# A change to a kernel

A Trainium2 kernel in Tile. Each change is traced through the code before it is run; then its result is given, and at the end why.

## The inputs

From the reference program:

~~~python
D_MODEL = 1024
BATCH = 1
SEQ = 2048
DEPTH = 1
DEC_BATCH = 8
DEC_SEQ = 16
PAST_LEN = 512
CHUNK = 64
D_MIX = 2 * D_MODEL
HEAD_DIM = 64
D_A = 3 * D_MIX // 8
H_A = D_A // HEAD_DIM
R_W = 64
R_A = 64
GN_EPS = 64e-5
D_B = 3 * D_MIX // 8
H_B = D_B // HEAD_DIM
N_GROUPS = 2
HPG = H_B // N_GROUPS
D_STATE = 128
CONV_W = 4
CONV_DIM = D_B + 2 * N_GROUPS * D_STATE
D_C = D_MIX - D_A - D_B
H_C = D_C // HEAD_DIM
SB_BLOCK = 128
W_SHIFT = 3 * D_A + R_W + R_A
O1 = W_SHIFT
O2 = O1 + D_A
O3 = O2 + D_B
O4 = O3 + CONV_DIM
O5 = O4 + H_B
O6 = O5 + D_C
O7 = O6 + D_C
O8 = O7 + D_C
N_IN = O8 + D_C
IN_SPLITS = (O1, O2, O3, O4, O5, O6, O7, O8)
kernel_name = 'hybrid_rwkv7_mamba2_stickbreaking_stream_step'
_first_inputs = setup_inputs
_narrow_inputs = setup_inputs
~~~

The reference program's inputs, by name, type and shape:

~~~text
x_prompt: float32 [1, 2048, 1024]
x_sample: float32 [8, 16, 1024]
state_rwkv: float32 [1, 8, 12, 64, 64]
state_rwkv_shift: float32 [1, 8, 1, 2432]
state_ssm: float32 [1, 8, 12, 64, 128]
state_conv: float32 [1, 8, 3, 1280]
cache_sb_k: float32 [1, 8, 8, 512, 64]
cache_sb_v: float32 [1, 8, 8, 512, 64]
norm_w: float32 [1, 1024]
w_in: float32 [1, 1024, 7308]
w_out: float32 [1, 2048, 1024]
rwkv_mu: float32 [1, 2432]
rwkv_w0: float32 [1, 768]
rwkv_w2: float32 [1, 64, 768]
rwkv_a0: float32 [1, 768]
rwkv_a2: float32 [1, 64, 768]
rwkv_k_k: float32 [1, 768]
rwkv_k_a: float32 [1, 768]
rwkv_r_k: float32 [1, 12, 64]
rwkv_ln_w: float32 [1, 768]
rwkv_ln_b: float32 [1, 768]
ssm_conv_w: float32 [1, 4, 1280]
ssm_conv_b: float32 [1, 1280]
ssm_dt_bias: float32 [1, 12]
ssm_A_log: float32 [1, 12]
ssm_D: float32 [1, 12]
ssm_norm_w: float32 [1, 768]
sb_q_norm_w: float32 [1, 64]
sb_k_norm_w: float32 [1, 64]
~~~

## The kernel

This version passes the check below. Parts that the changes do not touch are left out, as marked.

~~~python
import math
from contextlib import ExitStack
import concourse.bass as bass
import concourse.tile as tile
from concourse import mybir
F32 = mybir.dt.float32
F32R = mybir.dt.float32r
BF16 = mybir.dt.bfloat16
I32 = mybir.dt.int32
AF = mybir.ActivationFunctionType
ALU = mybir.AluOpType
AX = mybir.AxisListType
PSUM = bass.MemoryType.PSUM
DRAM = bass.MemoryType.DRAM
D = 1024
SEQ = 2048
NS = 8
LS = 16
PAST = 512
NTOK = SEQ + NS * LS
WSH = 2432
C_R, C_K, C_V, C_LO, C_G = 0, 768, 1536, 2304, 2432
C_Z, C_X, C_DT = 3200, 3968, 5248
C_Q, C_SK, C_SV, C_SG = 5260, 5772, 6284, 6796
KAPPA = math.exp(-0.5)
NEG = -1.0e30
V_MU, V_W0, V_A0, V_KK, V_KA, V_RK, V_LNW, V_LNB = 0, 19, 25, 31, 37, 43, 49, 55
V_CW, V_CB, V_NW, V_SNW, V_QW, V_N = 61, 101, 111, 119, 125, 126
class Unit:
    def __init__(self, g, c0, n):
        self.c0, self.n = c0, n
        self.np = max(0, min(n, g.np - c0))
        self.s = self.np < n
        self.ncp = self.np // 64
        self.nch = n // 64
        self.tag = "s" if self.np == 0 else ""
class Group:
    def __init__(self, p0, np_, sample, pieces, units):
        self.p0, self.np, self.s = p0, np_, sample
        self.n = np_ + (NS * LS if sample else 0)
        self.nt = self.n // 128
        self.tiles = [(128 * i, p0 + 128 * i if 128 * i < np_ else None) for i in range(self.nt)]
        cut = lambda sizes: [Unit(self, sum(sizes[:i]), m) for i, m in enumerate(sizes)]
        self.pieces, self.units = cut(pieces), cut(units)
        self.pn = max(pieces)
    def tok(self, c):
        return self.p0 + c if c < self.np else SEQ + c - self.np
    def segs(self, c0, n):
        r = []
        if c0 < self.np:
            r.append((c0, min(n, self.np - c0), self.tok(c0)))
        if c0 + n > self.np:
            a = max(c0, self.np)
            r.append((a, c0 + n - a, self.tok(a)))
        return r
GROUPS = [
# ... lines 57 to 61 left out
UN = 256
class Plan:
    LAG = {"T": {"T": 0.11}, "S": {"S": 0.143, "T": 0.283, "V": 0.131, "G": 0.159}, "V": {"V": 0.127, "T": 0.233, "G": 0.155},
           "G": {"G": 0.11, "S": 0.488, "T": 0.151, "V": 0.074}, "Y": {}}
    BANK = (1 << 512) - 1
    AHEAD, WINDOW = ("pd", "pg"), 200
    OTHER = {"T": 0.197, "S": 0.12, "V": 0.128, "G": 0.07, "Y": 0.91}
    def __init__(self, tc):
        self.tc, self.on, self.ops, self.masks = tc, False, [], {}
        self.report = None
        self.old = set()
    def engine(self, e, eng):
        plan = self
        class Engine:
            def __getattr__(self, nm):
                f = getattr(eng, nm)
                def call(*a, **k):
                    return plan.take(e, nm, f, a, k) if plan.on else f(*a, **k)
                setattr(self, nm, call)
                return call
        return Engine()
    def take(self, e, nm, f, a, k):
        outs = [k[x] for x in ("out", "accum_out") if k.get(x) is not None]
        ins = [x for y, x in k.items() if y not in ("out", "accum_out") and hasattr(x, "tensor")]
        aps = [x for x in a if hasattr(x, "tensor")]
        if "out" not in k:
            outs.append(aps.pop(0))
        self.ops.append((e, nm, f, a, k, outs, ins + aps))
# ... lines 90 to 131 left out
    def dma(out, in_):
        n = math.prod(out.shape) * 4
        return n, min(out.ap[-1][1] if out.ap[-1][0] == 1 else 1, in_.ap[-1][1] if in_.ap[-1][0] == 1 else 1) * 4
    def emit(self):
        self.on = False
# ... lines 137 to 140 left out
        rings, tiles, touched = {}, {}, {}
# ... lines 142 to 206 left out
        def add(l, a, b):
            l[a:b] = [v + 1 for v in l[a:b]]
# ... lines 209 to 235 left out
        after = {}
        banks = [{x.name for x in op[5] + op[6] if x.space == PSUM} for op in ops]
        bank = {}
# ... lines 239 to 320 left out
        for i in seq:
            e, nm, f, a, k = ops[i][:5]
            r = f(*a, **k).ins
            if e in prev:
                self.tc.add_manual_dep(r, prev[e], NOSYNC, reason="order of the engine")
            for j in after[i] + list(begins[i]):
                if eng[j] != e:
                    self.tc.add_manual_dep(r, ins[j], NOSYNC, reason="order of the buffers")
            ins[i] = prev[e] = r.name
        return max(clock.values())
NOSYNC = mybir.DependencyInfo(mybir.DependencyClass.NoSync, mybir.DependencyReason.DATA)
def build(tc, nc, A, O):
    ctx = ExitStack()
    with ctx:
        _build(ctx, tc, nc, A, O)
def _build(ctx, tc, nc, A, O):
    plan = Plan(tc)
    V, S, G, T, Y = (plan.engine(e, x) for e, x in zip("VSGTY", (nc.vector, nc.scalar, nc.gpsimd, nc.tensor, nc.sync)))
    cp = ctx.enter_context(tc.tile_pool(name="const", bufs=1))
    ph = ExitStack()
    cp1 = ph.enter_context(tc.tile_pool(name="const1", bufs=1))
    wp = ph.enter_context(tc.tile_pool(name="w", bufs=2))
    sp = ph.enter_context(tc.tile_pool(name="small", bufs=2))
    spool = ph.enter_context(tc.tile_pool(name="sb", bufs=1))
    hp = ph.enter_context(tc.tile_pool(name="h", bufs=1))
    first = ExitStack()
    hps = first.enter_context(tc.tile_pool(name="hs", bufs=1))
    pp = ph.enter_context(tc.tile_pool(name="psum", bufs=2, space=PSUM))
    dr = ctx.enter_context(tc.tile_pool(name="scratch", bufs=1, space=DRAM))
    def pd(cols=512):
        return pp.tile([128, 512], F32, name="pd", tag="pd", bufs=3)
    def pg():
        return pp.tile([128, 512], F32, name="pg", tag="pg", bufs=3)
    def pz():
        return pp.tile([128, 512], F32, name="pz", tag="pz", bufs=1)
    def py():
        return pp.tile([128, 512], F32, name="py", tag="py", bufs=1)
    def mm(out, lhsT, rhs, start=True, stop=True):
        T.matmul(out, lhsT, rhs, start=start, stop=stop, skip_group_check=True)
    def f32(ap):
        return ap.bitcast(F32)
    def const(shape, name, dt=F32, pool=cp1):
        return pool.tile(shape, dt, name=name)
    ident = const([128, 128], "ident", pool=cp)
    G.memset(ident, 1.0)
    G.affine_select(out=ident, in_=ident, pattern=[[-1, 128]], compare_op=ALU.is_equal, fill=0.0,
                    base=0, channel_multiplier=1)
    identb = const([128, 128], "identb", BF16, cp)
    V.tensor_copy(identb, ident)
    def trn(out, in_):
        k = in_.shape[0]
        T.transpose(out, in_, ident[0:k, 0:k])
# ... lines 373 to 375 left out
    G.affine_select(out=bd3, in_=bd3, pattern=[[-16, 8], [0, 16]], compare_op=ALU.is_ge, fill=0.0,
                    base=0, channel_multiplier=1)
    G.affine_select(out=bd3, in_=bd3, pattern=[[16, 8], [0, 16]], compare_op=ALU.is_ge, fill=0.0,
                    base=15, channel_multiplier=-1)
    tri = const([128, 128], "tri")
    G.memset(tri, 1.0)
    G.affine_select(out=tri, in_=tri, pattern=[[1, 128]], compare_op=ALU.is_ge, fill=0.0,
                    base=0, channel_multiplier=-1)
    tris = const([128, 128], "tris")
    G.memset(tris, 1.0)
    G.affine_select(out=tris, in_=tris, pattern=[[-1, 128]], compare_op=ALU.is_ge, fill=0.0,
                    base=-1, channel_multiplier=1)
# ... lines 388 to 425 left out
    def row(v0, n, ap):
        Y.dma_start(vrow[v0:v0 + n, :], ap)
# ... lines 428 to 441 left out
    def vc(i):
        return vec[:, i:i + 1]
# ... lines 444 to 449 left out
    def vh(i):
        return vech[:, i:i + 1]
# ... lines 452 to 480 left out
    oT = O["dbg"] if "dbg" in O else dr.tile([16, 128, NTOK], F32, name="oT")
    qS = dr.tile([4, 128, 4, 2, 512], F32, name="qS")
    kS = dr.tile([4, 128, 4, 2, 512], F32, name="kS")
    qkS = [dr.tile([128, 4, 128], F32, name=f"qk{i}S") for i in range(2)]
    vS = dr.tile([1 + NTOK, 512], F32, name="vS")
    vdS = dr.tile([SEQ, 8, 2, 64], F32, name="vdS")
    acS = dr.tile([12, NTOK], F32, name="acS")
    gS = dr.tile([4, 128, NTOK], F32, name="gS")
    yS = dr.tile([NTOK, D], F32, name="yS")
# ... lines 490 to 493 left out
    def xrows(p0):
        return xp[p0:p0 + 128, :] if p0 is not None else xs
    stg = tc.tile_pool(name="setup", bufs=1)
    with stg as st:
        a = st.tile([128, 2, 128], F32, name="a")
# ... lines 499 to 505 left out
        b = st.tile([120, 2, 128], F32, name="b")
# ... lines 507 to 513 left out
    def small_rsqrt(ss, n, scale, eps, tag):
        m = sp.tile([128, n], F32, name="rq_m", tag=tag + "m")
        y = sp.tile([128, n], F32, name="rq_y", tag=tag + "y")
        t = sp.tile([128, n], F32, name="rq_t", tag=tag + "t")
        V.tensor_scalar(m, ss, scale, eps, ALU.mult, ALU.add)
        V.tensor_scalar(y.bitcast(I32), m.bitcast(I32), -0.5, 1597463007.0, ALU.mult, ALU.add)
        for _ in range(3):
            V.tensor_tensor(t, y, y, ALU.mult)
            V.scalar_tensor_tensor(t, t, -0.5, m, ALU.mult, ALU.mult)
            V.scalar_tensor_tensor(y, t, 1.5, y, ALU.add, ALU.mult)
        return y
    def split(raw, hi, lo, eng_hi=None, eng_lo=None):
        (eng_hi or S.copy)(hi, raw)
        (eng_lo or V).tensor_tensor(lo, raw, f32(hi), ALU.subtract)
    def wtile(n):
        return [wp.tile([128, 536], F32 if nm == "wraw" else F32R, name=nm, tag=nm, bufs=4 if nm == "wraw" else 5)[:, 0:n]
                for nm in ("wraw", "whi", "wlo")]
    def tw(n):
        return wp.tile([128, 536], F32, name="tw", tag="tw", bufs=4)[:, 0:n]
    def wsplit(raw, hi, lo, eng):
        S.copy(hi, raw)
        eng.tensor_tensor(lo, raw, f32(hi), ALU.subtract)
        return hi, lo
    def wload(cols):
        res = []
        for half in range(2):
            raw, hi, lo = wtile(512)
            Y.dma_start(raw.rearrange("p (k c) -> p k c", c=128),
                        win[512 * half:512 * half + 512, cols:cols + 128].rearrange("(k p) c -> p k c", p=128))
            res.append([x.rearrange("p (k c) -> p k c", c=128) for x in wsplit(raw, hi, lo, G)])
        return res
# ... lines 545 to 557 left out
    def dense_t(h, w, c, n):
        hh, hl = h
        p = pd()
        for k in range(8):
            wh, wl = w[k // 4]
            mm(p[:, :n], wh[:, k % 4, :], hh[:, k, c:c + n], start=k == 0, stop=False)
            mm(p[:, :n], wh[:, k % 4, :], hl[:, k, c:c + n], start=False, stop=False)
            mm(p[:, :n], wl[:, k % 4, :], hh[:, k, c:c + n], start=False, stop=k == 7)
        return p
    def dense_n(h, w, c):
        hh, hl = h
        n, ws = w
        p = pd()
        for k in range(8):
            wh, wl = ws[k // 2]
            mm(p[:, :n], hh[:, k, c:c + 128], wh[:, k % 2, :], start=k == 0, stop=False)
            mm(p[:, :n], hh[:, k, c:c + 128], wl[:, k % 2, :], start=False, stop=False)
            mm(p[:, :n], hl[:, k, c:c + 128], wh[:, k % 2, :], start=False, stop=k == 7)
        return p
# ... lines 577 to 605 left out
    def xhalf(p0, q):
        x = spool.tile([128, 512], F32, name="sraw", tag="sraw", bufs=2)
        Y.dma_start(x, xrows(p0)[:, 512 * q:512 * q + 512])
        return x
    def h_scale(tiles, xs=None):
        n = len(tiles)
        ss = sp.tile([128, 2, 5], F32, name="hss", tag="hss")
        for i, (c, p0) in enumerate(tiles):
            for q in range(2):
                x = xs[i][q] if xs else xhalf(p0, q)
                S.activation(tw(512) if xs else x, x, AF.Square, accum_out=ss[:, q, i:i + 1])
        s1 = sp.tile([128, 5], F32, name="hs1", tag="hs1")
        V.tensor_tensor(s1[:, 0:n], ss[:, 0, 0:n], ss[:, 1, 0:n], ALU.add)
        r = small_rsqrt(s1[:, 0:n], n, 1.0 / D, 1e-6, "h")
        return [r[:, i:i + 1] for i in range(n)]
    def stage_h(g, rs, xs=None):
        h = [hp.tile([128, 8, 640], F32R, name=x, tag=x)[:, :, 0:g.n] for x in ("hh", "hl")]
# ... lines 623 to 634 left out
    def sb_piece(g, h, kind, j):
        c0 = {"q": C_Q, "k": C_SK, "v": C_SV}[kind]
# ... lines 637 to 640 left out
        for b in range(0, g.nt, 2):
            tl = g.tiles[b:b + 2]
            nt = len(tl)
            raw = spool.tile([128, 512], F32, name="sraw", tag="sraw", bufs=2).rearrange("p (i c) -> p i c", i=2)
# ... lines 645 to 650 left out
            if kind != "v":
                s4 = tw(256 * nt).rearrange("p (t d) -> p t d", d=64)
                G.tensor_tensor(s4, r4, r4, ALU.mult)
                ss = sp.tile([128, 8], F32, name="sss", tag="sss")
# ... lines 655 to 703 left out
    def sb_gate(g, h, j):
        w = wload(C_SG + 128 * j)
        for u in g.pieces:
            p = dense_t(h, w, u.c0, u.n)
            o = tw(u.n)
            silu2(o[:, :u.n], p[:, :u.n], u.n)
            for c, n, t in g.segs(u.c0, u.n):
                Y.dma_start(gS[j, :, t:t + n], o[:, c - u.c0:c - u.c0 + n])
    def silu2(out, p, n):
        s = tw(n)
        S.activation(s[:, :n], p, AF.Tanh, scale=0.5)
        V.scalar_tensor_tensor(out, s[:, :n], 1.0, p, ALU.add, ALU.mult)
    def w2load(pr):
        raw = wp.tile([128, 256], F32, name="w2l", bufs=1)
        hi = wp.tile([128, 256], F32R, name="w2h", bufs=1)
        lo = wp.tile([128, 256], F32R, name="w2o", bufs=1)
        for i, nm in enumerate(("rwkv_w2", "rwkv_a2")):
            Y.dma_start(raw[:, 128 * i:128 * i + 128],
                        A[nm][0, :, 128 * pr:128 * pr + 128].unsqueeze(0).to_broadcast([2, 64, 128]))
        return wsplit(raw, hi, lo, V)
    def shift(g, pool, p, u_, blk, us):
        n, np_ = u_.n, u_.np
        u = tw(n + 12)
        t = tw(n)
        if np_:
            G.tensor_copy(u[:, 0:1], carU[:, blk:blk + 1])
# ... lines 730 to 741 left out
    NSCR = 2
    NCH = 10
    dA = [dr.tile([NCH * 8192 + 4096], F32, name=f"dA{i}") for i in range(NSCR)]
    dD = [[dr.tile([NCH * 8192 + 4096], F32, name=f"dD{i}{x}") for x in range(2)] for i in range(NSCR)]
    def diag_view(flat, c0, n, i):
        a = flat[8192 * c0 + 1040 * i:8192 * (c0 + n) + 1040 * i].rearrange("(b x) -> b x", x=4096)[:, 0:1024]
        return a.rearrange("b (s t) -> b s t", t=64)[:, :, 0:16]
    def chunk_view(flat, c0, n):
        return flat[8192 * c0:8192 * (c0 + n)].rearrange("(c p t) -> p c t", p=128, t=64)
    def rwkv_pre(g, h, pool):
        w = wload(C_LO)
        ws = pool.tile([128, g.n], F32R, name="ws", tag="ws", bufs=1)
        as_ = pool.tile([128, g.n], F32R, name="as", tag="as", bufs=1)
        for u in g.pieces:
            n = u.n
            c = slice(u.c0, u.c0 + n)
            p = dense_t(h, w, u.c0, n)
            us = tw(n)
            shift(g, pool, p, u, 18, us)
            th = tw(n)[0:64]
            S.activation(th, us[0:64], AF.Tanh)
            V.tensor_copy(ws[0:64, c], th)
            V.tensor_tensor(ws[64:128, c], th, f32(ws[0:64, c]), ALU.subtract)
            V.tensor_copy(as_[64:128, c], us[64:128])
            V.tensor_tensor(as_[0:64, c], us[64:128], f32(as_[64:128, c]), ALU.subtract)
        return ws, as_
    def rwkv_dense(g, h, pr, pool, nms, D):
        for nm in nms:
            c0 = {"k": C_K, "r": C_R, "v": C_V, "g": C_G}[nm]
            w = wload(c0 + 128 * pr)
            if nm == "v":
                full = pool.tile([128, g.n + 128], F32, name="usv", tag="usv", bufs=2)
# ... lines 774 to 777 left out
            else:
                D[nm] = o = pool.tile([128, g.n], F32, name="us" + nm, tag="us" + nm, bufs=2 if nm == "k" else 1)
# ... lines 780 to 786 left out
    def rwkv_prep(g, u, d, D, lo, pr, pool, NB, w2):
        n, np_, nch, ncp = u.n, u.np, u.nch, u.ncp
# ... lines 789 to 793 left out
        NT = 1
        def tmp(nm):
            return pool.tile([128, UN], F32, name=nm, tag=nm, bufs=NT)
# ... lines 797 to 802 left out
        r2 = sp.tile([128, 4], F32, name="r2", tag="r2")
        V.tensor_scalar(r2[:, 0:2 * nw], p[:, 0:2 * nw], 1e-24, None, ALU.max)
        V.reciprocal(r2[:, 0:2 * nw], r2[:, 0:2 * nw])
        rb = pool.tile([128, 2, 2, 64], F32, name="rb", tag="rb", bufs=NT)
# ... lines 807 to 827 left out
        EL = ELS = ELl = None
        if np_:
            EL = pool.tile([128, UN // 64, 65], F32, name="EL", tag="EL", bufs=NT)
            G.memset(EL[:, :, 0:1], 1.0)
            S.activation(EL[:, 0:ncp, 1:65], c[:, :np_].rearrange("p (c t) -> p c t", t=64), AF.Exp, scale=-KAPPA / 2)
            ELl = pool.tile([128, UN // 64], F32, name="ELl", tag="ELl", bufs=NB)
            G.tensor_copy(ELl[:, 0:ncp], EL[:, 0:ncp, 64])
        if u.s:
            ELS = pool.tile([128, 8, 17], F32, name="ELS", tag="ELS", bufs=1)
            G.memset(ELS[:, :, 0:1], 1.0)
            S.activation(ELS[:, :, 1:17], c[:, np_:n].rearrange("p (b t) -> p b t", t=16), AF.Exp, scale=-KAPPA / 2)
        EN = c
# ... lines 840 to 845 left out
        ST = pool.tile([128, nch, 2, 128], F32, name="ST", tag="ST" + u.tag, bufs=nb)
        BK = pool.tile([128, nch, 128], F32, name="BK", tag="BK", bufs=NT)
# ... lines 848 to 867 left out
        GB = pool.tile([128, nch, 128], F32, name="GB", tag="GB" + u.tag, bufs=nb)
# ... lines 869 to 871 left out
        for c_ in range(m):
# ... lines 873 to 875 left out
        for h in range(2):
            o, q_ = slice(64 * h, 64 * h + 64), slice(64 - 64 * h, 128 - 64 * h)
            p3 = p[h][:, 0:128 * m].rearrange("p (c t) -> p c t", t=128)
            mb = lambda x: mk[x].unsqueeze(1).to_broadcast([64, m, 128])
            V.tensor_tensor(GB[o, 0:m, :], p3[o], mb(o), ALU.mult)
            V.tensor_tensor(ST[q_, 0:m, h, :], p3[q_], mb(q_), ALU.mult)
        BKn = pool.tile([128, nch, 128], F32, name="BKn", tag="BKn" + u.tag, bufs=nb)
        RV = pool.tile([128, nch, 2, 64], F32, name="RV", tag="RV" + u.tag, bufs=nb)
        p = pg()
        for c_ in range(m):
            trn(p[:, 128 * c_:128 * c_ + 128], BK[:, c_, :])
        S.copy(BKn, p[:, 0:128 * m].rearrange("p (c k) -> p c k", k=128))
        for c0 in range(0, nch + 1, 4):
            m = min(4, nch + 1 - c0)
            p = pg()
            for c_ in range(m):
                trn(p[:, 128 * c_:128 * c_ + 128], v_f[:, 64 * (c0 + c_):64 * (c0 + c_) + 128])
            p3 = p[:, 0:128 * m].rearrange("p (c k) -> p c k", k=128)
            e = min(m, nch - c0)
            if e > 0:
                S.copy(RV[64:128, c0:c0 + e, 0, :], p3[64:128, 0:e, 0:64])
            f = 1 if c0 == 0 else 0
            S.copy(RV[0:64, c0 + f - 1:c0 + m - 1, 1, :], p3[0:64, f:m, 64:128])
        rk = q
        V.scalar_tensor_tensor(rk[:, :n], r_s, vh(V_RK + pr), km[:, :n], ALU.mult, ALU.mult)
        p = pg()
        mm(p[:, :n], ob, rk[:, :n])
        bo = pool.tile([128, n], F32, name="bo", tag="bo" + u.tag, bufs=nb)
        V.tensor_tensor(bo, p[:, :n], v_s, ALU.mult)
        d.update(EL=ELl, ELS=ELS, ST=ST, GB=GB, BKn=BKn, RV=RV, bo=bo)
    def rwkv_inv(g, uds, ix, pool):
        da, dd = dA[ix], dD[ix]
        c0, n = uds[0][0].c0 // 64, sum(u.nch for u, _ in uds)
        nb = 1
        for u, d in uds:
            Y.dma_start(chunk_view(da, u.c0 // 64, u.nch), d["GB"][:, 0:u.nch, 0:64])
        P = 8 * n
        AT = pool.tile([P, 16, 16], F32, name="AT", tag="AT", bufs=nb)
        DN = pool.tile([P, 16, 16], F32, name="DN", tag="DN", bufs=nb)
        DX = pool.tile([P, 16, 16], F32, name="DX", tag="DX", bufs=nb)
        for i in range(4):
            Y.dma_start(AT[2 * n * i:2 * n * i + 2 * n], diag_view(da, c0, n, i))
        G.memset(DN, 0.0)
        G.memset(DN.rearrange("p a b -> p (a b)")[:, 0:256:17], 1.0)
        V.tensor_copy(DN[:, 1, 0:1], AT[:, 0, 1:2])
        for i in range(2, 16):
            pr_ = pool.tile([P, 15, 15], F32, name="fs", tag="fs", bufs=1)
            V.tensor_tensor(pr_[:, 0:i, 0:i], AT[:, 0:i, i].unsqueeze(1).to_broadcast([P, i, i]),
                            DN[:, 0:i, 0:i].rearrange("p j c -> p c j"), ALU.mult)
            V.reduce_sum(DN[:, i, 0:i], pr_[:, 0:i, 0:i], axis=AX.X)
        V.tensor_copy(DX, DN.rearrange("p a b -> p b a"))
        for src, dst in ((DN, dd[0]), (DX, dd[1])):
            for i in range(4):
                Y.dma_start(diag_view(dst, c0, n, i), src[2 * n * i:2 * n * i + 2 * n])
        for u, d in uds:
            Dt = pool.tile([128, u.nch, 64], F32, name="Dt", tag="Dt" + u.tag, bufs=1 if u.tag else 2)
            Y.dma_start(Dt, chunk_view(dd[1], u.c0 // 64, u.nch))
            if u.s:
                d["T"] = Dt
                continue
            Dn = pool.tile([128, u.nch, 64], F32, name="Dn", tag="Dn", bufs=2)
            Y.dma_start(Dn, chunk_view(dd[0], u.c0 // 64, u.nch))
            V.tensor_tensor(d["GB"][:, :, 0:64], d["GB"][:, :, 0:64],
                            offd.unsqueeze(1).to_broadcast([128, u.nch, 64]), ALU.mult)
            d.update(Dn=Dn, Dt=Dt)
    def rwkv_inv2(u, d, pool, NB):
        if u.s:
            return
        GB, Dn, Dt = d["GB"], d["Dn"], d["Dt"]
        nq = u.nch
        U = Dn
        p = pg()
        for c_ in range(nq):
            for h in range(2):
                o = slice(64 * h, 64 * h + 64)
                mm(p[o, 64 * c_:64 * c_ + 64], GB[o, c_, 0:64], Dn[o, c_, :])
        S.copy(U, p[:, 0:64 * nq].rearrange("p (c t) -> p c t", t=64))
        Tt = pool.tile([128, nq, 64], F32, name="Tt", tag="Tt", bufs=NB)
        R = Dt
        for k in range(3):
            p = pg()
            for c_ in range(nq):
                for h in range(2):
                    o = slice(64 * h, 64 * h + 64)
                    mm(p[o, 64 * c_:64 * c_ + 64], U[o, c_, :], R[o, c_, :])
            V.tensor_tensor(Tt, p[:, 0:64 * nq].rearrange("p (c t) -> p c t", t=64), Dt, ALU.add)
            R = Tt
        d["T"] = Tt
    def rwkv_chain(u, d, pr, pool, S0T, prv, nxt):
        ST, GB, BKn, RV, EL, ELS, Tt = (d[x] for x in ("ST", "GB", "BKn", "RV", "EL", "ELS", "T"))
        Ysb = pool.tile([128, UN // 64, 64], F32, name="Ysb", tag="Ysb", bufs=2)
        hs = (slice(0, 64), slice(64, 128))
        if u.np and prv is None:
            for h in range(2):
                G.tensor_copy(RV[hs[h], 0, h, :], Spp[hs[h], pr, :])
        Sn = None
        if u.s:
            Sn = S0T
            SM = pool.tile([128, 4, 128], F32, name="SM", tag="s0r", bufs=1)
            G.memset(SM, 0.0)
        yp = py()
        for c_ in range(u.nch):
            smp = c_ >= u.ncp
            cs = c_ - u.ncp
            yc = slice(64 * c_, 64 * c_ + 64)
            zp = pz()
            if smp:
                for h in range(2):
                    G.memset(RV[hs[h], c_, h, :], 0.0)
                    for x in range(2):
                        for b in range(4):
                            t_ = slice(64 * x + 16 * b, 64 * x + 16 * b + 16)
                            G.tensor_copy(SM[hs[h], b, t_], ST[hs[h], c_, h, t_])
            for h in range(2):
                o = hs[h]
                mm(zp[o, 0:64], ST[:, c_, h, 0:64], RV[:, c_, h, :], True, not smp)
                if smp:
                    for b in range(4):
                        mm(zp[o, 0:64], SM[o, b, 0:64], S0T[o, 4 * cs + b, :], False, b == 3)
            Z = pool.tile([128, 64], F32, name="Z", tag="Z", bufs=3)
            S.copy(Z, zp[:, 0:64])
            for h in range(2):
                o = hs[h]
                mm(yp[o, yc], ST[:, c_, h, 64:128], RV[:, c_, h, :], True, False)
                if smp:
                    for b in range(4):
                        mm(yp[o, yc], SM[o, b, 64:128], S0T[o, 4 * cs + b, :], False, False)
            up = zp[:, 128:384]
            if not smp:
                for h in range(2):
                    mm(up[hs[h], 0:64], ident[hs[h], hs[h]], RV[hs[h], c_, h, :], False, False)
            for h in range(2):
                mm(zp[hs[h], 64:128], Tt[hs[h], c_, :], Z[hs[h], :], False, True)
            for h in range(2):
                S.copy(RV[hs[h], c_, h, :], zp[hs[h], 64:128])
            if not smp:
                for h in range(2):
                    mm(up[hs[h], 0:64], BKn[:, c_, 64 * h:64 * h + 64], RV[:, c_, h, :], False, True)
                for h in range(2):
                    if c_ < u.ncp - 1:
                        dst = RV[hs[h], c_ + 1, h, :]
                    else:
                        dst = nxt["RV"][hs[h], 0, h, :] if nxt else Spp[hs[h], pr, :]
                    V.tensor_scalar(dst, up[hs[h], 0:64], EL[hs[h], c_:c_ + 1], None, ALU.mult)
            else:
                for h in range(2):
                    rvm = tw(256).rearrange("p (b v) -> p b v", v=64)
                    V.tensor_tensor(rvm, RV[:, c_, h, :].unsqueeze(1).to_broadcast([128, 4, 64]),
                                    rm4.unsqueeze(2).to_broadcast([128, 4, 64]), ALU.mult)
                    mm(up[hs[h], 0:256], BKn[:, c_, 64 * h:64 * h + 64], rvm.rearrange("p b v -> p (b v)"), False, True)
                sl = slice(4 * cs, 4 * cs + 4)
                u3 = up[:, 0:256].rearrange("p (b v) -> p b v", v=64)
                V.tensor_tensor(Sn[:, sl, :], u3, S0T[:, sl, :], ALU.add)
                V.tensor_tensor(Sn[:, sl, :], Sn[:, sl, :], ELS[:, sl, 16:17].to_broadcast([128, 4, 64]), ALU.mult)
            for h in range(2):
                mm(yp[hs[h], yc], GB[hs[h], c_, 64:128], RV[hs[h], c_, h, :], False, True)
        S.copy(Ysb[:, 0:u.nch, :], yp[:, 0:u.n].rearrange("p (c v) -> p c v", v=64))
        return Ysb, Sn
    def rwkv_out(g, u, d, gate, pr, Ysb, pool):
        n, m = u.n, u.nch
        y3 = Ysb[:, 0:m, :]
        mean = sp.tile([128, 6], F32, name="gmean", tag="gmean")
        V.reduce_sum(mean[:, 0:m], y3, axis=AX.X)
        V.tensor_scalar(mean[:, 0:m], mean[:, 0:m], 1.0 / 64, None, ALU.mult)
        V.tensor_tensor(y3, y3, mean[:, 0:m].unsqueeze(2).to_broadcast([128, m, 64]), ALU.subtract)
        sq = pool.tile([128, UN], F32, name="ysq", tag="oo", bufs=1 if g.s else 2)
        s3 = sq[:, 0:n].rearrange("p (c v) -> p c v", v=64)
        G.tensor_tensor(s3, y3, y3, ALU.mult)
        var = sp.tile([128, 6], F32, name="gvar", tag="gvar")
        V.reduce_sum(var[:, 0:m], s3, axis=AX.X)
        rs = small_rsqrt(var[:, 0:m], m, 1.0 / 64, 64e-5, "g")
        V.tensor_tensor(y3, y3, rs.unsqueeze(2).to_broadcast([128, m, 64]), ALU.mult)
        p = py()
        for c_ in range(m):
            for o in (slice(0, 64), slice(64, 128)):
                mm(p[o, 64 * c_:64 * c_ + 64], Ysb[o, c_, :], ident[o, o])
        o = pool.tile([128, UN], F32, name="oo", tag="oo", bufs=1 if g.s else 2)
        S.activation(o[:, :n], p[:, :n], AF.Identity, bias=vh(V_LNB + pr), scale=vh(V_LNW + pr))
        G.tensor_tensor(o[:, :n], o[:, :n], d["bo"], ALU.add)
        G.tensor_tensor(o[:, :n], o[:, :n], gate[:, u.c0:u.c0 + n], ALU.mult)
        for c, k, t in g.segs(u.c0, n):
            Y.dma_start(oT[pr, :, t:t + k], o[:, c - u.c0:c - u.c0 + k])
    def rwkv_states_in(pr, pool):
        S0T = pool.tile([128, 8, 64], F32, name="S0T", tag="S0T", bufs=1)
        for q in range(2):
            raw = pool.tile([64, 4, 128], F32, name="s0r", tag="s0r", bufs=1)
            for b in range(4):
                Y.dma_start(raw[:, b, :].rearrange("v (h k) -> v h k", h=2),
                            A["state_rwkv"][0, 4 * q + b, 2 * pr:2 * pr + 2].rearrange("h v k -> v h k"))
            p = py()
            for b in range(4):
                trn(p[:, 64 * b:64 * b + 64], raw[:, b, :])
            S.copy(S0T[:, 4 * q:4 * q + 4, :], p[:, 0:256].rearrange("p (b v) -> p b v", v=64))
        return S0T
    def rwkv_states_out(pr, Sn, pool):
        for q in range(2):
            res = pool.tile([64, 4, 128], F32, name="s1r", tag="s0r", bufs=1)
            p = py()
            for b in range(4):
                trn(p[0:64, 128 * b:128 * b + 128], Sn[:, 4 * q + b, :])
            S.copy(res, p[0:64].rearrange("p (b k) -> p b k", k=128))
            for b in range(4):
                Y.dma_start(O["s_rwkv"][0, 4 * q + b, 2 * pr:2 * pr + 2].rearrange("h v k -> v h k"),
                            res[:, b, :].rearrange("v (h k) -> v h k", h=2))
# ... lines 1080 to 1083 left out
        def dense(pr, nms):
            if pr < 6:
                rwkv_dense(g, h, pr, dpool, nms, Ds[pr])
        us = [u for u in g.units if not u.s]
        smp = [(len(us), u) for u in g.units if u.s]
        todo = [(pr, k) for pr in range(6) for k in range(len(us))]
        w2 = {}
        def prep(i):
            if i < len(todo):
                pr, k = todo[i]
                if k == 0:
                    w2[pr] = w2load(pr)
                uds = [(us[k], ds[pr][k])]
                if k == len(us) - 1:
                    uds += [(u, ds[pr][j]) for j, u in smp]
                for u, d in uds:
                    rwkv_prep(g, u, d, Ds[pr], lo, pr, pool, NB, w2[pr])
                rwkv_inv(g, uds, pr % NSCR, pool)
        def inv2(i):
            if i < len(todo):
                pr, k = todo[i]
                rwkv_inv2(us[k], ds[pr][k], pool, NB)
        done = []
        def out():
            if done:
                done.pop()()
# ... lines 1110 to 1148 left out
    def ssd_dt(g, pool):
        nt = g.nt
        x = dtv[:, 0:nt, :]
        e = pool.tile([128, 5, 12], F32, name="dte", tag="dte", bufs=1)
# ... lines 1153 to 1155 left out
        dt = pool.tile([128, 5, 12], F32, name="dt", tag="dt", bufs=1)
        V.tensor_tensor(dt[:, 0:nt], e[:, 0:nt], x, ALU.max)
        da = pool.tile([128, 5, 12], F32, name="da", tag="da", bufs=1)
# ... lines 1159 to 1165 left out
        acs = pool.tile([128, 5, 12], F32, name="acs", tag="acs", bufs=1)
        V.tensor_copy(acs[:, 0:nt], p4[:, :, 0, :])
        ex = pool.tile([128, 5, 2, 12], F32, name="ex", tag="ex", bufs=1)
# ... lines 1169 to 1205 left out
    def ssd_parts(g, h, pool, nb):
        st = {}
        nt = g.nt
        def steps():
            st["dt"] = ssd_dt(g, pool)
        def conv(gr, j):
            kb = (3 * gr + j) if j < 3 else (6 + gr if j == 3 else 8 + gr)
            w = wload(C_X + 128 * kb)
            o = st[gr, j] = pool.tile([128, g.n], F32, name=f"xc{j}", tag=f"xc{j}", bufs=nb)
            for u in g.pieces:
                p = dense_t(h, w, u.c0, u.n)
                conv_block(g, u, p, kb, pool, o[:, u.c0:u.c0 + u.n])
        def scan(gr, ti):
            c, p0 = g.tiles[ti]
            if ti == 0:
                st["y", gr] = pool.tile([128, nt, 384], F32, name="ysb", tag="ysb", bufs=nb)
            ssd_tile(g, gr, c, p0, ti, [st[gr, j] for j in range(5)], *st["dt"], st["y", gr], pool, nb)
        def gate(gr, ti, c0, z):
            yy = st["y", gr][:, ti, c0:c0 + z.shape[1]]
            G.tensor_tensor(yy, yy, z, ALU.mult)
        def gates(j):
            w = wload_n([(C_Z + 256 * j, 256)])
            if j == 1:
                z1 = st["z"] = pool.tile([128, nt, 128], F32, name="zz", tag="zz", bufs=1)
# ... lines 1230 to 1243 left out
        def norm(gr):
            ysb = st["y", gr]
            ss = sp.tile([128, 5], F32, name="nss", tag="nss")
# ... lines 1247 to 1269 left out
    def ssd_tile(g, gr, c, p0, ti, xc, dt, acs, ex, ysb, pool, nb):
        smp = p0 is None
        cs = slice(c, c + 128)
        hg = slice(6 * gr, 6 * gr + 6)
        tg = g.tok(c)
        def hv(x):
            return x.rearrange("p (h v) -> p h v", v=64)
# ... lines 1277 to 1279 left out
        xdt = pool.tile([128, 384], F32, name="xdt", tag="xdt", bufs=nb)
        xD = pool.tile([128, 384], F32, name="xD", tag="xD", bufs=nb)
        xe = pool.tile([128, 384], F32, name="xe", tag="xe", bufs=nb)
# ... lines 1283 to 1288 left out
        Bn = pool.tile([128, 128], F32, name="Bn", tag="Bn", bufs=2)
        S.copy(Bn, p[:, 0:128])
        mm(p[:, 128:256], xc[3][:, cs], xc[4][:, cs])
        sc = pool.tile([128, 128], F32, name="sc", tag="sc", bufs=2)
        V.tensor_tensor(sc, p[:, 128:256], triS if smp else tri, ALU.mult)
        ab = pool.tile([128, 6, 128], F32, name="ab", tag="ab", bufs=2)
        Y.dma_start(ab, acS[hg, tg:tg + 128].unsqueeze(0).to_broadcast([128, 6, 128]))
        if smp:
            cd = sp.tile([128, 6, 8], F32, name="cdS", tag="cdS")
            S.activation(cd, ab.rearrange("p h (b t) -> p h b t", t=16)[:, :, :, 15], AF.Exp)
        else:
            cd = sp.tile([128, 6], F32, name="cd", tag="cd")
            S.activation(cd, ab[:, :, 127], AF.Exp)
        M = ab
        for h in range(6):
            S.activation(M[:, h, :], ab[:, h, :], AF.Relu, bias=acs[:, ti, 6 * gr + h:6 * gr + h + 1], scale=-1.0)
        S.activation(M, M, AF.Exp, scale=-1.0)
# ... lines 1306 to 1310 left out
        if not smp:
            mm(yf[:, 0:384], xc[4][:, cs], Ssm[:, hg, :].rearrange("p h v -> p (h v)"))
            up = pd()
            mm(up[:, 0:384], Bn, xe)
            V.tensor_tensor(Ssm[:, hg, :], Ssm[:, hg, :], bc(cd), ALU.mult)
            V.tensor_tensor(Ssm[:, hg, :], Ssm[:, hg, :], hv(up[:, 0:384]), ALU.add)
        else:
            CM = pool.tile([128, 8, 128], F32, name="CM", tag="CM", bufs=1)
# ... lines 1319 to 1321 left out
            for b in range(NS):
                raw = pool.tile([128, 3, 128], F32, name="s0", tag="s0", bufs=nb)
# ... lines 1324 to 1327 left out
                s0 = pool.tile([128, 384], F32, name="s0T", tag="s0T", bufs=2)
                S.copy(s0, p[:, 0:384])
                mm(yf[:, 0:384], CM[:, b, :], s0, b == 0, b == 7)
                xm = pool.tile([128, 384], F32, name="xm", tag="xm", bufs=nb)
                V.tensor_scalar(xm, xe, rm8[:, b:b + 1], None, ALU.mult)
                up = pd()
                mm(up[:, 0:384], Bn, xm)
                V.tensor_tensor(hv(s0), hv(s0), bc(cd[:, :, b]), ALU.mult)
                V.tensor_tensor(s0, s0, up[:, 0:384], ALU.add)
                p = pg()
                for a in range(3):
                    trn(p[:, 128 * a:128 * a + 128], s0[:, 128 * a:128 * a + 128])
                s1 = pool.tile([128, 3, 128], F32, name="s1", tag="s1", bufs=nb)
# ... lines 1341 to 1346 left out
    zz = tw(320)
    G.memset(zz, 0.0)
    for i in range(NSCR):
        for x in range(2):
            for y in range(2):
                Y.dma_start(dD[i][x][40960 * y:40960 * y + 40960].rearrange("(p n) -> p n", p=128), zz)
    for i in range(2):
        Y.dma_start(vS[0:1, 256 * i:256 * i + 256], zz[0:1, 0:256])
    def pieces(g, h, what):
        return [lambda kind=x[0], j=int(x[1]): sb_piece(g, h, kind, j) for x in what.split()]
    def proj_parts(g):
        r = []
        for c0 in range(0, D, 512):
            for c, n, t in g.segs(0, g.n):
                r += [(t + 128 * i, min(2, n // 128 - i), c0, 512) for i in range(0, n // 128, 2)]
        return r
    def spread(fill, parts, lo, hi):
        for i, f in enumerate(parts):
            fill.setdefault(lo + i * (hi - lo + 1) // len(parts), []).append(f)
    def mixed(*ls):
        return [f for _, _, f in sorted(((i + 0.5) / len(l), j, f) for j, l in enumerate(ls) for i, f in enumerate(l))]
    def following(gi, nh):
        ng = GROUPS[gi + 1]
        rs = []
        return [lambda: rs.append(h_scale(ng.tiles))], [lambda: nh.extend(stage_h(ng, rs[0]))], pieces(ng, nh, "q0 q1 k0 k1 v0 v1")
    g = GROUPS[0]
    plan.on = True
    with tc.tile_pool(name="m", bufs=1) as pool:
        xt = []
        for i, (c, p0) in enumerate(g.tiles):
            xt.append([pool.tile([128, 640], F32, name="x0", tag=f"xc{i}", bufs=2)[:, 0:512] for q in range(2)])
# ... lines 1378 to 1381 left out
        parts = ssd_parts(g, h, pool, 2)
        fs = [[lambda j=j: sb_gate(g, h, j) for j in range(4)], pieces(g, h, "q1 k0 k1 v0 v1")]
        a, b = parts[1:14], parts[14:]
        for f in [parts[0]] + a[:5] + [f for x in zip(a[5:10], b[:5]) for f in x] + a[10:] + b[5:]:
# ... lines 1386 to 1389 left out
        plan.on = True
# ... lines 1391 to 1395 left out
    with tc.tile_pool(name="r0", bufs=1) as pool:
        rw.send((pool, fill))
        w = pool.tile([128, 4, 128], F32, name="wv")
# ... lines 1399 to 1413 left out
        plan.on = True
    first.close()
    with tc.tile_pool(name="r", bufs=1) as pool:
# ... lines 1417 to 1444 left out
    with tc.tile_pool(name="fin", bufs=1) as pool:
        r = pool.tile([64, 6, 128], F32, name="r")
# ... lines 1447 to 1453 left out
        s = pool.tile([128, 6, 128], F32, name="s")
# ... lines 1455 to 1462 left out
        u = pool.tile([128, 4, 128], F32, name="u")
# ... lines 1464 to 1472 left out
    pp = ctx.enter_context(tc.tile_pool(name="psum2", bufs=1, space=PSUM))
    def psum2(tag, bufs):
        return lambda: pp.tile([128, 512], F32, name=tag, tag=tag, bufs=bufs)
    zt, pt, ot_, acct = psum2("zt", 3), psum2("pt", 2), psum2("ot", 1), psum2("acc", 2)
    kp = ctx.enter_context(tc.tile_pool(name="att", bufs=2))
    zeros = kp.tile([128, 528], F32, name="zeros", bufs=1)
    G.memset(zeros, 0.0)
    vlr = kp.tile([16, 8, 64], F32, name="vlr", bufs=1)
    Y.dma_start(vlr, vS[1:1 + SEQ].rearrange("(a p) (h d) -> p a h d", p=128, d=64)[127])
    vlast = kp.tile([16, 8, 128], F32R, name="vlast", bufs=1)
    S.copy(vlast[:, :, 0:64], vlr)
    V.tensor_tensor(vlast[:, :, 64:128], vlr, f32(vlast[:, :, 0:64]), ALU.subtract)
    seltile = kp.tile([16, 16], F32R, name="seltile", bufs=1)
    V.tensor_copy(seltile, ident[0:16, 0:16])
    def sample_load(pool):
        QS = pool.tile([128, 4, 128], F32, name="QS")
        KS = pool.tile([128, 4, 128], F32, name="KS")
        oS = pool.tile([128, 4, 128], F32, name="oS")
        Y.dma_start(QS, qkS[0])
        Y.dma_start(KS, qkS[1])
        return QS, KS, oS
    def att_sample(b, pool, QS, KS, oS):
        kc = pool.tile([128, 4, 8, 64], F32, name="kc")
        vc_ = pool.tile([128, 4, 8, 64], F32, name="vc")
# ... lines 1497 to 1499 left out
        vn = pool.tile([16, 512], F32, name="vn")
        Y.dma_start(vn, vS[1 + SEQ + 16 * b:17 + SEQ + 16 * b, :])
        kT = pool.tile([128, 4, 528], F32, name="kT")
# ... lines 1503 to 1508 left out
        qb = pool.tile([128, 4, 32], F32, name="qb")
# ... lines 1510 to 1518 left out
        sg = pool.tile([128, 528], F32, name="sgS")
        ke = pool.tile([128, 528], F32, name="keS")
        I = pool.tile([128, 529], F32, name="IS")
# ... lines 1522 to 1532 left out
        aT = pool.tile([128, 5, 128], F32, name="aTS")
# ... lines 1534 to 1542 left out
    def gated(o, j, t, n, oh, ol):
        g = kp.tile([128, 512], F32, name="gy", tag="gy", bufs=2)[:, 0:n]
        Y.dma_start(g, gS[j, :, t:t + n])
        V.scalar_tensor_tensor(o, o, 0.5, g, ALU.mult, ALU.mult)
        if "dbg" in O:
            Y.dma_start(oT[12 + j, :, t:t + n], o)
        S.copy(oh, o)
        V.tensor_tensor(ol, o, f32(oh), ALU.subtract)
    def att_head(h, q0, oc):
# ... lines 1552 to 1554 left out
        K = [None] * nk
        qt = kp.tile([128, 512], F32R, name="qt", tag="qt", bufs=2)
        G.dma_start(qt, qS[pr, ro, q0 // 512].rearrange("p x t -> x p t"))
        for j in range(nk - 1, -1, -1):
            kk = kp.tile([128, 1024], F32R, name="kk", tag="kk", bufs=6)
            G.dma_start(kk, kS[pr, ro, j].rearrange("p x t -> p (x t)").unsqueeze(0).to_broadcast([2, 64, 1024]))
            vv = kp.tile([128, 4, 128], F32R, name="vv", tag="vv", bufs=6)
            G.dma_start(vv, vdS[512 * j:512 * j + 512, h].rearrange("(i p) x d -> p i (x d)", p=128))
            K[j] = (kk, vv)
        for sub in range(2):
# ... lines 1565 to 1568 left out
            for j in range(nk - 1, -1, -1):
# ... lines 1570 to 1572 left out
                aH = kp.tile([128, 4, 256], F32R, name="aH", tag="aH", bufs=2)
                aL = kp.tile([128, 4, 256], F32R, name="aL", tag="aL", bufs=2)
                for t in range(2):
# ... lines 1576 to 1582 left out
                    ke = kp.tile([128, 512], F32, name="ke", tag="ke", bufs=4)
                    I = kp.tile([128, 512], F32, name="I", tag="I", bufs=6)
# ... lines 1585 to 1601 left out
            t_ = kp.tile([128, 256], F32, name="ot", tag="ot", bufs=2)
# ... lines 1603 to 1605 left out
    def project_c(t, n, oh, ol):
        for i in range(n // 128):
            tk = slice(t + 128 * i, t + 128 * i + 128)
            dst = O["y_p"][0, tk] if t < SEQ else O["y_s"].rearrange("b t d -> (b t) d")
            for half in range(2):
                cq = slice(512 * half, 512 * half + 512)
                x = kp.tile([128, 512], F32, name="xr", tag="xr", bufs=2)
# ... lines 1613 to 1621 left out
    wch = kp.tile([128, 4, D], F32R, name="wch", bufs=1)
    wcl = kp.tile([128, 4, D], F32R, name="wcl", bufs=1)
    for k in range(4):
        for half in range(2):
            cq = slice(512 * half, 512 * half + 512)
            raw = kp.tile([128, 512], F32, name="wcr", tag="xr", bufs=2)
            Y.dma_start(raw, wout[1536 + 128 * k:1536 + 128 * k + 128, cq])
            wsplit(raw, wch[:, k, cq], wcl[:, k, cq], V)
    def att_stage(q0, before, fill):
        oh = kp.tile([128, 4, 512], F32R, name="och", tag="och", bufs=1)
        ol = kp.tile([128, 4, 512], F32R, name="ocl", tag="ocl", bufs=1)
        for h in range(8):
            if h % 2 == 0:
                oc = kp.tile([128, 512], F32, name="oc", tag="oc", bufs=2)
# ... lines 1636 to 1642 left out
    plan.on = True
    with tc.tile_pool(name="rest", bufs=1) as pool:
        tiles = lambda: [pool.tile([128, 512], F32 if nm == "pr" else F32R, name=nm, tag=nm, bufs=4)
                         for nm in ("pr", "ph", "pl")]
        xtile = lambda: pool.tile([128, 512], F32, name="px", tag="px", bufs=2)
        todo = proj_parts(GROUPS[-1])
        def fill(h):
            if h % 2 == 1 and todo:
                project_ab(*todo.pop(0), tiles, acct, xtile)
        before = att_stage(0, None, fill)
        plan.emit()
        plan.on = True
    with tc.tile_pool(name="attS", bufs=1) as pool:
        smp = sample_load(pool)
        before = att_stage(512, before, lambda h: att_sample(h, pool, *smp))
        oh = kp.tile([128, 4, 128], F32R, name="osh", bufs=1)
        ol = kp.tile([128, 4, 128], F32R, name="osl", bufs=1)
        for j in range(4):
            gated(smp[2][:, j, :], j, SEQ, 128, oh[:, j, :], ol[:, j, :])
        before = att_stage(1024, before, lambda h: project_c(SEQ, 128, oh, ol) if h == 0 else None)
        plan.emit()
        plan.on = True
    before = att_stage(1536, before, lambda h: None)
    project_c(*before)
    plan.emit()
_INS = ["x_prompt", "x_sample", "state_rwkv", "state_rwkv_shift", "state_ssm", "state_conv", "cache_sb_k", "cache_sb_v",
# ... lines 1669 to 1671 left out
_OUTS = [("y_p", (1, 2048, 1024)), ("y_s", (8, 16, 1024)), ("p_rwkv", (1, 1, 12, 64, 64)), ("p_shift", (1, 1, 1, 2432)),
# ... lines 1673 to 1676 left out
def kernel(**inputs):
# ... lines 1678 to 1684 left out
    for name in _INS:
        a = _np.ascontiguousarray(inputs[name])
        arrays[f"in_{name}"] = a
        A[name] = nc.dram_tensor(f"in_{name}", a.shape, _mybir.dt.from_np(a.dtype), kind="ExternalInput").ap()
    for name, shape in _OUTS:
        O[name] = nc.dram_tensor(f"out_{name}", shape, F32, kind="ExternalOutput").ap()
# ... lines 1691 to 1695 left out
~~~

## The check

Each version is built for the chip and then run in the instruction-level simulator with its race detector on. The run must end, and the outputs must be finite and agree with the reference within bounds. A version can fail by a data race, a semaphore race, a deadlock, NaN or inf, wrong values, a read of memory that it has not written, or a refusal by the build. The simulator fills memory that was never written with NaN and refuses most reads of bytes that still belong to an earlier tile. Tile gives a tile its slot at its first write; tiles of one tag take their slots in the order in which the code first writes them, while other ready work may be reordered; a deadlock over slots is found when the kernel is built.

## Change 1, to the kernel above

~~~diff
--- before.py
+++ after.py
@@ -977,7 +977,7 @@
         for c_ in range(u.nch):
             smp = c_ >= u.ncp
             cs = c_ - u.ncp
-            yc = slice(64 * c_, 64 * c_ + 64)
+            yo = lambda c_, h: yp[hs[c_ % 2], 64 * (c_ // 2 * 2 + h):64 * (c_ // 2 * 2 + h) + 64]
             zp = pz()
             if smp:
                 for h in range(2):
@@ -995,11 +995,12 @@
             Z = pool.tile([128, 64], F32, name="Z", tag="Z", bufs=3)
             S.copy(Z, zp[:, 0:64])
             for h in range(2):
-                o = hs[h]
-                mm(yp[o, yc], ST[:, c_, h, 64:128], RV[:, c_, h, :], True, False)
+                if c_:
+                    mm(yo(c_ - 1, h), GB[hs[h], c_ - 1, 64:128], RV[hs[h], c_ - 1, h, :], False, True)
+                mm(yo(c_, h), ST[:, c_, h, 64:128], RV[:, c_, h, :], c_ < 2 and not h, False)
                 if smp:
                     for b in range(4):
-                        mm(yp[o, yc], SM[o, b, 64:128], S0T[o, 4 * cs + b, :], False, False)
+                        mm(yo(c_, h), SM[hs[h], b, 64:128], S0T[hs[h], 4 * cs + b, :], False, False)
             up = zp[:, 128:384]
             if not smp:
                 for h in range(2):
@@ -1027,8 +1028,8 @@
                 u3 = up[:, 0:256].rearrange("p (b v) -> p b v", v=64)
                 V.tensor_tensor(Sn[:, sl, :], u3, S0T[:, sl, :], ALU.add)
                 V.tensor_tensor(Sn[:, sl, :], Sn[:, sl, :], ELS[:, sl, 16:17].to_broadcast([128, 4, 64]), ALU.mult)
-            for h in range(2):
-                mm(yp[hs[h], yc], GB[hs[h], c_, 64:128], RV[hs[h], c_, h, :], False, True)
+        for h in range(2):
+            mm(yo(u.nch - 1, h), GB[hs[h], u.nch - 1, 64:128], RV[hs[h], u.nch - 1, h, :], False, True)
         S.copy(Ysb[:, 0:u.nch, :], yp[:, 0:u.n].rearrange("p (c v) -> p c v", v=64))
         return Ysb, Sn
     def rwkv_out(g, u, d, gate, pr, Ysb, pool):
@@ -1046,9 +1047,8 @@
         rs = small_rsqrt(var[:, 0:m], m, 1.0 / 64, 64e-5, "g")
         V.tensor_tensor(y3, y3, rs.unsqueeze(2).to_broadcast([128, m, 64]), ALU.mult)
         p = py()
-        for c_ in range(m):
-            for o in (slice(0, 64), slice(64, 128)):
-                mm(p[o, 64 * c_:64 * c_ + 64], Ysb[o, c_, :], ident[o, o])
+        for i in range(m // 2):
+            trn(p[:, 128 * i:128 * i + 128], Ysb[:, 2 * i:2 * i + 2, :].rearrange("p h v -> p (h v)"))
         o = pool.tile([128, UN], F32, name="oo", tag="oo", bufs=1 if g.s else 2)
         S.activation(o[:, :n], p[:, :n], AF.Identity, bias=vh(V_LNB + pr), scale=vh(V_LNW + pr))
         G.tensor_tensor(o[:, :n], o[:, :n], d["bo"], ALU.add)
~~~

### Trace

1. The diff in its order.
   - Hunk 1: `yc` goes. `yo(c_, h)` addresses `yp` at partitions `hs[c_ % 2]`, columns `64 * (c_ // 2 * 2 + h)` and 64 on. PSUM tag `py`, one bank.
   - Hunk 2: the `GB` product of chunk c_-1 moves into chunk c_'s `for h` loop, before the `ST` product. The `start` flag becomes `c_ < 2 and not h`. The `SM` products go to `yo(c_, h)`.
   - Hunk 3: the `GB` product at the end of each chunk goes. One pair for chunk `u.nch - 1` follows the loop.
   - Hunk 4: in `rwkv_out`, the per-head identity products become `m // 2` calls of `trn` on [128, 128] slices of `Ysb`. Bank `py`.

2. Layout, run for nch = 4.
   - c_=0: h=0 goes to rows 0-63, columns 0-63; h=1 to rows 0-63, columns 64-127.
   - c_=1: rows 64-127, the same two column blocks.
   - c_=2: rows 0-63, columns 128-191 and 192-255.
   - c_=3: rows 64-127, the same two column blocks.
   Together they fill 128 rows by 256 columns, which `S.copy(Ysb[:, 0:u.nch, :], yp[:, 0:u.n]...)` reads. No hole remains for an even nch. The sizes of the units are in the left-out lines of `GROUPS`, but `UN = 256`, the 128-token sample span and `nt = n // 128` all suggest even counts; an odd count cannot be shown here.

3. Do mean and variance still belong to one token and head? `Ysb` slot s = 2i+h on partition 64*parity+t holds the 64 values v of token t of chunk 2i+parity, head h. `V.reduce_sum(mean[:, 0:m], y3, axis=AX.X)` sums over v per (partition, slot). One token and one head; correct.

4. The transposes: input slice `Ysb[:, 2 * i:2 * i + 2, :]` is 128 partitions by (h, v) = 128. The result has rows 64h+v and columns 128i+64*parity+t, which equals 64*c_+t. That is the layout that `S.activation(o[:, :n], p[:, :n]...)` scales by `vh(V_LNW + pr)` per channel and that `d["bo"]` and the gate use. `trn` takes `ident[0:128, 0:128]`, F32 like the input, and an F32 PSUM output, so the operands match. Columns 0 to n-1 are written for even m.

5. Written bits, since `start` is now rarer. The Trainium skill states that a first matmul clears the bits of its whole 2 KiB bank on the quadrants it writes, and that a later one without the flag overwrites where the bit is clear and adds where it is set.
   - c_=0, h=0: start, clears quadrants 0-1.
   - c_=0, h=1: no start, columns 64-127 clear, so overwrite.
   - c_=1: `GB` of chunk 0 head 0 adds onto rows 0-63; `ST` head 0 with start clears quadrants 2-3 only; then `GB` of chunk 0 head 1 adds on rows 0-63, whose bits stand; `ST` head 1 overwrites clear columns.
   - c_=2: no start, columns 128-255 of quadrants 0-1 still clear, so overwrite.
   - c_=3: the same on quadrants 2-3.
   With the old flag on every chunk the delayed `GB` would lose its sum; the new condition prevents it.

6. Does the delayed `GB` product read changed data? It reads `RV[hs[h], c_ - 1, h, :]`. The last writer is `S.copy(RV[hs[h], c_, h, :], zp[hs[h], 64:128])` in chunk c_-1. In chunk c_ the writes target `RV[..., c_, ...]` and `c_ + 1`, or `nxt["RV"]` at the last chunk. Nothing touches index c_-1. `GB` is not written in the chain. Values are sound.

7. Operand partitions. `GB[hs[h], ...]` and `RV[hs[h], ...]` both start at 64h, output at 64*(c_%2). This gives tile positions such as (64, 0) and (0, 64). Row from the SBUF start, column from the PSUM start, each at 0 or 64: legal by the tiling rule. `SM[hs[h], b, 64:128]` and `S0T[hs[h], ...]` pair likewise.

8. Row tiles against the output quadrants. Formerly head 0 (rows 0-63 of the array) wrote quadrants 0-1 and head 1 (rows 64-127) wrote quadrants 2-3. Now both heads of one chunk write the same quadrants of the same bank. The Trainium skill's PSUM page states that two TensorE writes from different row tiles into one bank and quadrant at the same time raise a collision, and that software must keep them apart. Matmuls on distinct row groups run concurrently, about 4 ns apart.

9. Are they kept apart inside the loop? Trip c_=1 on TensorE: `GB` head 0 (K = 64, row tile 0), `ST` head 0 (K = 128, all rows), `GB` head 1 (row tile 64), `ST` head 1 (K = 128). A full-height matmul stands between the two half-height ones, occupying both row groups. For a sample chunk: `SM` head 0 b=0..3 (row tile 0) writes `hs[c_ % 2]`; `GB` head 1 of c_-1 follows at row tile 64 in the other quadrants, then full `ST` head 1, then `SM` head 1 at row tile 64. The pair on the same quadrants has the full `ST` between. In the traced order every such pair in the loop has a full-height product between.

10. And after the loop? Quoted: `for h in range(2): mm(yo(u.nch - 1, h), GB[hs[h], u.nch - 1, 64:128], RV[hs[h], u.nch - 1, h, :], False, True)`. For nch = 4: head 0 reads partitions 0-63 and writes rows 64-127, columns 128-191; head 1 reads partitions 64-127 and writes rows 64-127, columns 192-255. These are adjacent, K = 64 each, row tiles 0 and 64, same bank, same quadrants 2-3, 64 columns each. No full-height product stands between them in the code.

11. Does anything order that pair? Both are TensorE instructions, with no semaphore between them. Both wait on the same ScalarE copies of `RV`, which are long done. Disjoint columns do not help, because the collision goes by bank and quadrant. Queue order on TensorE does not separate different row tiles; the exception for Tile says precisely that row tiles need their own PSUM tiles. `Plan` may place another product between them, but its ordering lines are left out, and `emit` adds only NoSync edges in the printed part. The pair occurs once per unit for six head pairs, so many chances exist.

12. Remaining places: `py` has one slot, and the moved pair precedes `S.copy(Ysb...)`, so release order is unchanged. The removed `rwkv_out` products only shorten the stream. No new SBUF tile appears.

13. Weighing: layout, bits, reads and transposes hold. The one open fault is the closing pair, concurrent row tiles in one bank and quadrant. It depends on whether the hidden plan order separates the pair and whether the check watches TensorE against itself. The forecast is a PSUM bank conflict, reported as a data race; a pass is the alternative.

Verdict before the run: it fails with a data race (chance of passing: 33 in 100).

### Result

The version failed with a data race.

~~~text
PsumBankConflict: PSUM bank conflict (core 0): PE WRITE(py_3666) and the earlier PE WRITE(py_3666) both use PSUM bank 6, partitions 0-31, and nothing orders them: the earlier instruction is PE instruction #1744 and engine PE is only synchronized with PE instructions through #1716. PSUM collision: two Tensor Engine matmuls from different row tiles (stationary operands at SBUF partitions 0 and 64, tiling mode 64x64) write the same PSUM bank quadrant (partitions 0-63 and 0-63) without ordering. The PE array runs different row tiles of one tiling mode concurrently; on trn2 this is NRT error 1004 (PSUM_COLLISION) at 4 or more fp32 columns per matmul and silently wrong sums at 1-2 columns.
Prior Instruction I-5827 :  PE Matmult out=[dt.float32@py_3666_set:[[512, 64], [1, 64]]] in=[dt.float32@S0T_3659_set+64:[[512, 64], [1, 64]], dt.float32@SM_3665_set+192:[[512, 64], [1, 64]]] start_tensor_calc=False stop_tensor_calc=False tile_size=(64, 64) tile_position=(0, 0)  update:S[PE_49]+=3
Current Instruction I-5828 :  PE Matmult out=[dt.float32@py_3666_set+64:[[512, 64], [1, 64]]] in=[dt.float32@S0T_3659_set+32768:[[512, 64], [1, 64]], dt.float32@SM_3665_set+32832:[[512, 64], [1, 64]]] start_tensor_calc=False stop_tensor_calc=False tile_size=(64, 64) tile_position=(64, 0) 
~~~

## Trying a fix

The message names two `SM` products: I-5827 reads `S0T` at +64 and `SM` at +192, so head 0, b=1; I-5828 reads +32768 and +32832, so partition 64, b=0, head 1. Their outputs are `py_3666` columns 0 and 64, both on partitions 0-63, in bank 6, from row tiles 0 and 64. The code has head 0's b=2 and b=3 and the full `ST` product of head 1 between them, so `Plan` has likely reordered products on disjoint columns. The new `yo` line set it off: it picks partitions by `c_ % 2`, not by head. The closing `GB` pair has the same slip. Each head's half-height products can be given their own quadrants, which serves whatever the order; all eight PSUM banks are taken. Accumulating by head and rearranging at evacuation cures every pair.

~~~diff
--- before.py
+++ after.py
@@ -978,5 +978,5 @@
             smp = c_ >= u.ncp
             cs = c_ - u.ncp
-            yo = lambda c_, h: yp[hs[c_ % 2], 64 * (c_ // 2 * 2 + h):64 * (c_ // 2 * 2 + h) + 64]
+            yo = lambda c_, h: yp[hs[h], 64 * c_:64 * c_ + 64]
             zp = pz()
             if smp:
@@ -998,5 +998,5 @@
                 if c_:
                     mm(yo(c_ - 1, h), GB[hs[h], c_ - 1, 64:128], RV[hs[h], c_ - 1, h, :], False, True)
-                mm(yo(c_, h), ST[:, c_, h, 64:128], RV[:, c_, h, :], c_ < 2 and not h, False)
+                mm(yo(c_, h), ST[:, c_, h, 64:128], RV[:, c_, h, :], not c_, False)
                 if smp:
                     for b in range(4):
@@ -1031,5 +1031,8 @@
         for h in range(2):
             mm(yo(u.nch - 1, h), GB[hs[h], u.nch - 1, 64:128], RV[hs[h], u.nch - 1, h, :], False, True)
-        S.copy(Ysb[:, 0:u.nch, :], yp[:, 0:u.n].rearrange("p (c v) -> p c v", v=64))
+        yq = yp[:, 0:u.n].rearrange("p (c v) -> p c v", v=64)
+        for x in range(2):
+            for h in range(2):
+                V.tensor_copy(Ysb[hs[x], h:u.nch:2, :], yq[hs[h], x:u.nch:2, :])
         return Ysb, Sn
     def rwkv_out(g, u, d, gate, pr, Ysb, pool):
~~~

Head 0 now writes only partitions 0-63 and head 1 only 64-127, as in the passing kernel, so reordering cannot put two row tiles on one quadrant. Each head's first `ST` clears its own quadrants; later chunks overwrite clear columns. Four copies fill the layout that the transposes need, for an even `nch`. Risks are the stepped, partition-crossing PSUM reads, hidden rules of `Plan` for start flags, and an odd unit; no tile is added. A pass is likelier. Chance of passing: 82 in 100.

The patched version passed the check.

The run confirms that the patch clears the reported conflict with no second fault behind it; it was not run on a chip. It cures the fault: half-height products of the two heads now write different quadrants, in any order. The change's parity rows in `yp` are given up, and the single `S.copy`, which the change had kept from the kernel, becomes four `V.tensor_copy` calls; the delayed `GB` products and the transposes stay. The new start flag was not tested alone.

## Why change 1 failed

The rule is on the Trainium skill's PSUM page and in the message: two matmuls from different row tiles must not write one bank and quadrant at the same time, even in disjoint columns. Before the change the output rows `hs[h]` kept the heads on different quadrants, whatever order `Plan` gave. The fault is real on the chip: the page measures the collision error at 4 or more fp32 columns per matmul, and these products write 64.

The trace in hindsight. The forecast was right. Steps 8, 10 and 11 found the mechanism, but the pair they led to is not the one reported.

Step 9, "The pair on the same quadrants has the full `ST` between", relied on source order. The consecutive numbers I-5827 and I-5828 suggest that the emitted order differs, but the ordering lines of `Plan` are left out, so this is inferred. Step 13, "The one open fault is the closing pair", is false: the sample `SM` products collide. Step 11's "the same ScalarE copies of `RV`" is also false: each head has its own `S.copy`.

Step 11 did note that the order of `Plan` is left out, yet step 9 closed on the source order. The result settles that the check watches TensorE against itself. The closing `GB` pair was not run separately in the form that step 10 quotes. The patched version keeps that pair, with its heads on different quadrants, and passes.

To carry over. When a change moves matmuls from different row tiles, here with operands that start at partitions 0 and 64, onto the same PSUM bank and output quadrant, look for real ordering between every such pair. A full-height product between them in the source does not count.
